# Two gated linear-attention branches, gated merge, output projection and squared-ReLU MLP

A Trainium2 kernel in raw Bass, and a series of changes to it. Each change is traced through the code, then its result is given.

The step projects the input through weight slabs streamed by the sync queue, runs four GLA heads and eight HGRN head pairs, merges the two branches, and finishes with an output projection and a squared-ReLU MLP. Each slab `(m, par)` is cut into four units: ACT rounds the weights into `w_hi`, DVE stores the remainder in `w_lo`, and PE accumulates both into `acc[par]`. Between the units of one head or pair the engines interleave the previous one's tail, passing scores, outputs and states through four `spare` PSUM banks. Each bank has a numbered sequence of fills per head, guarded by `full[bank]` and `free[bank]`. Monotonic semaphores such as `mm_done`, `level_ready`, `guess_made`, `on_made` and `on_hi` order everything else, and `me.link` orders dependent instructions on one engine.

## The inputs

The reference program's inputs, by name, type and shape:

~~~text
x_prompt: float32 [1, 256, 2048]
x_sample: float32 [8, 8, 2048]
state_gla: float32 [1, 8, 4, 256, 512]
state_hgrn: float32 [1, 8, 16, 128, 128]
norm_mix: float32 [1, 2048]
w_in: float32 [1, 2048, 18448]
w_gate2: float32 [1, 16, 1024]
b_gate2: float32 [1, 1024]
gla_norm: float32 [1, 512]
hg_norm: float32 [1, 128]
hg_lower_bound: float32 [2, 2048]
w_branch_a: float32 [1, 2048, 2048]
w_branch_b: float32 [1, 2048, 2048]
w_out: float32 [1, 2048, 2048]
norm_mlp: float32 [1, 2048]
w_up: float32 [1, 2048, 8192]
w_down: float32 [1, 8192, 2048]
norm_final: float32 [2048]
~~~

## The kernel

This version passes the check below. Parts that the changes do not touch are left out, as marked.

~~~python
from contextlib import ExitStack, contextmanager
import concourse.bass as bass
from concourse import mybir
ALU = mybir.AluOpType
ACT = mybir.ActivationFunctionType
F32 = mybir.dt.float32
F32R = mybir.dt.float32r
U8 = mybir.dt.uint8
P = 128
D = 2048
KT = D // P
NPR = 256
SB, SL = 8, 8
NSM = SB * SL
T = NPR + NSM
HA, DKA, DVA = 4, 256, 512
HB = 16
HPAIRS = HB // 2
RANK = 16
FF = 4 * D
EPS = 1e-6
GATE_NORM = 16.0
W2 = 256
NS2 = D // W2
UNITS = 4
UK = KT // UNITS
QUARTERS = FF // D
SCRATCH = 9836
LEVELS = 8
C_QA, C_KA, C_VA, C_GR = 0, 1024, 2048, 4096
C_RA = C_GR + RANK
C_QB, C_FB, C_IB, C_RB, C_MA, C_MB = (C_RA + D * (1 + n) for n in range(6))
M_GLA, M_MA = 0, 3 * HA
M_HG = M_MA + NS2
M_MB = M_HG + 2 * HPAIRS
M_OUT = M_MB + NS2
M_UP = M_OUT + NS2 // 2
M_DOWN = M_UP + NS2 // 2
M_Q = NS2
V_MIX, V_MLP, V_FIN, V_LB0, V_LB1, V_BG, V_GA, V_GB = 0, 16, 32, 48, 64, 80, 88, 92
V_N = 93
GLA, HG = 0, 1
FILLS0 = (1, 0, 0, 0)
FILLS = ((10, 4, 13, 13), (7, 5, 5, 5))
def per(phase, n, gla, hg, k):
    return n * gla + k if phase == GLA else n * hg + (HA * gla + k)
def fills(bank, phase, n, k):
    return per(phase, n, FILLS[0][bank], FILLS[1][bank], k + FILLS0[bank])
def wait_from(eng, sem, value):
    if not isinstance(value, int) or value > 0:
        eng.wait_ge(sem, value)
class Tally:
    def __init__(self, eng, sem):
        self.eng, self.sem, self.before, self.here = eng, sem, 0, 0
    def link(self, ins, wait=None):
        ins.then_inc(self.sem, 1)
        self.here += 1
        if wait is None:
            self.eng.wait_ge(self.sem, self.before + self.here)
        else:
            wait(self.eng, self.sem, self.before + self.here)
# ... lines 62 to 69 left out
def gated_merge_step(nc, x_t, state_gla, state_hgrn, vectors, w_in, w_gate2, w_branch_a, w_branch_b, w_out,
# ... lines 71 to 73 left out
    with ctx:
        def sb(name, shape, dt=F32):
            return ctx.enter_context(nc.sbuf_tensor(name, shape, dt))
        def sem(name):
            return ctx.enter_context(nc.semaphore(name))
# ... lines 79 to 98 left out
        AT_Q = 2 * T
        AT_K = AT_Q + 2 * T
        AT_G = AT_K + 2 * T
        AT_TOT = AT_G + 2 * T
        AT_V = AT_TOT + 2 * 310
        AT_SC = AT_V + 2 * T
        AT_U = AT_SC + 2 * 448
        AT_PS = AT_U + 4096
        AT_KTOK = AT_PS + 2 * P
# ... lines 108 to 136 left out
        def pair_guess(n):
            return b_lo[:, bass.ds(2 * n, 2), :]
# ... lines 139 to 146 left out
        TOT_AT = (None, 0, 160, 240, 280, 296, 304, 308)
        TOT_N = (T, 160, 80, 40, 16, 8, 4, 2)
        def tot(level):
            return g if level == 0 else tots[:, :, TOT_AT[level]:TOT_AT[level] + TOT_N[level]]
        def halves(v, level):
            if len(v.shape) == 3:
                return v.rearrange("p j (n h b) -> p j n h b", h=2, b=1 << level)
            return v.rearrange("p (n h b) -> p n h b", h=2, b=1 << level)
        def own_tot(j, b):
            at = TOT_AT[3] + NPR // SL + b
            return tots[:, j, at:at + 1]
        acc = [ctx.enter_context(nc.psum_tensor(f"acc{n}", [P, 2, 512], F32)) for n in range(2)]
        spare = [ctx.enter_context(nc.psum_tensor(f"spare{n}", [P, 512], F32)) for n in range(4)]
# ... lines 160 to 208 left out
        LATE = fills(0, HG, HPAIRS, 0)
        block = ctx.enter_context(nc.Block())
        def was_read(eng, bank, phase, n, fill, apart=False):
            if apart:
                wait_apart(eng, free[bank], fills(bank, phase, n, fill) + 1)
            else:
                eng.wait_ge(free[bank], fills(bank, phase, n, fill) + 1)
        def slab_done(eng, m, par):
            eng.wait_ge(mm_done, 8 * m + (4 * par + 4))
        def slab_read(eng, m, par):
            eng.wait_ge(acc_free[par], m + 1)
        def wait_apart(eng, sem, value):
            eng.wait_ge(sem, value)
            if not isinstance(value, int):
                eng.sem_inc(went_on[eng.engine], 1)
        def level_bank(phase, level):
            bank, fill = ((0, 0), (2, 0), (3, 0), (0, 1), (1, 1), (0, 2), (1, 2), (0, 3))[level]
            return bank, fill + (1 if phase == GLA and bank == 0 else 0)
        STATES_FILL = (((2, 4), (3, 4)), ((0, 6), (1, 4)))
        V_FILL, K_FILL = (1, 1), (3, 2)
        def score_fill(phase, n):
            bank, fill = level_bank(phase, LEVELS - 1)
            return bank, phase, n, fill
        def after(m, par):
            return (m, 1) if par == 0 else (m + 1, 0)
        @block.sync
        def _(sp):
# ... lines 236 to 240 left out
            def slab(m, par, weights, row, col):
                for half in range(2):
                    slot = 2 * par + half
                    if not isinstance(m, int) or m >= 1:
                        wait_apart(sp, lo_made, 8 * m + (4 * par + 2 * half + 2 - 8))
                    src = weights[bass.ds(row + half * (D // 2), D // 2), bass.ds(col, W2)]
                    sp.dma_start(raw[:, slot, :, :], src.rearrange("(k p) n -> p k n", p=P))\
# ... lines 248 to 290 left out
        def _(pool):
            def own_rows(dst, src, b):
                return pool.tensor_scalar(dst, src, own[:, b:b + 1], 1.0, ALU.mult, ALU.mult)
            def gate_weights(h):
                pool.dma_start(wg[:], w_gate2[:, bass.ds(DKA * h, DKA)]).then_inc(wg_in, 16)
            def gla_states(h, last=False):
# ... lines 297 to 301 left out
                def rows(b):
                    if b >= 2:
                        wait_apart(pool, full[3], fills(3, GLA, h, 4 + b - 2) + 1)
                    own_rows(k_own[0:NSM, b % 2, 0:DKA], k_tok[0:NSM, 2, :], b).then_inc(k_own_made, 1)
                for b in range(4):
                    load(b)
# ... lines 308 to 318 left out
                if not last:
                    wait_apart(pool, full[1], fills(1, GLA, h, 0) + 1)
                    gate_weights(h + 1)
                was_read(pool, 3, GLA, h, 12, apart=True)
                dst = gla_prompt[bass.ds(h, 1)].rearrange("h (j p) v -> p (h j) v", p=P)
                pool.dma_start(dst, ps_gla).then_inc(ps_out, 16)
            def hgrn_states(n, first):
                if first:
                    pool.wait_ge(heads_ready, HA)
                for j in range(2):
                    wait_apart(pool, st_out[j], 16 * per(HG, n, 2, 1, 0))
                    src = state_hgrn[:, bass.ds(2 * n + j, 1)].rearrange("b h k v -> k (b h) v")
                    pool.dma_start(st_hg[:, j], src).then_inc(st_in[j], 16)
                was_read(pool, 3, HG, n, K_FILL[HG], apart=True)
                wait_apart(pool, full[3], fills(3, HG, n, 3) + 1)
                for c in range(4):
                    j, half = 1 - c // 2, c % 2
                    if c >= 2:
                        bank, fill = STATES_FILL[1][half]
                        wait_apart(pool, full[bank], fills(bank, HG, n, fill) + 1)
                    for b in range(4):
                        ins = own_rows(k_own[0:NSM, half, b * P:(b + 1) * P],
                                       k_tok[0:NSM, 2, j * P:(j + 1) * P], 4 * half + b)
                    ins.then_inc(k_own_made, 1)
                was_read(pool, 0, HG, n, 5, apart=True)
                pool.dma_start(hgrn_prompt[bass.ds(2 * n, 2)].rearrange("h k v -> k h v"), ps_hg)\
                    .then_inc(ps_out, 16)
                for j in (1, 0):
                    was_read(pool, (3, 1)[j], HG, n, 4, apart=True)
                    dst = hgrn_sample[:, bass.ds(2 * n + j, 1)].rearrange("b h k v -> k (b h) v")
                    pool.dma_start(dst, st_hg[:, j]).then_inc(st_out[j], 16)
            pool.wait_ge(consts_in, 16 * 5)
            gate_weights(0)
            pool.wait_ge(h_ready, 4)
# ... lines 353 to 357 left out
            with pool.Fori(1, HPAIRS) as n:
                hgrn_states(n, False)
            pool.wait_ge(heads_ready, HA + HPAIRS)
            for j in range(2):
                pool.wait_ge(st_out[j], 16 * per(HG, HPAIRS, 2, 1, 0))
            for j in range(2, 4):
                pool.wait_ge(st_out[j], 16 * 2 * HA)
            pool.wait_ge(ps_out, 16 * (HA + HPAIRS))
            pool.dma_start(x_res, x_t.rearrange("(k p) t -> p k t", p=P)).then_inc(x_res_in, 16)
        @block.tensor
        def _(pe):
            def unit(m, par, u, hi, lo, blocks=2):
# ... lines 370 to 380 left out
                ins.then_inc(mm_done, 1)
            def empty(bank, phase, n, fill):
                wait_from(pe, free[bank], fills(bank, phase, n, fill))
            def small(out, lhs, rhs, start=True, stop=True):
                return pe.matmul(out, lhs, rhs, start=start, stop=stop, skip_group_check=True)
            def scores(phase, n, level):
                pe.wait_ge(level_ready, per(phase, n, LEVELS, LEVELS, level + 1))
                first_bank, fill = level_bank(phase, level)
                heads = 2 if phase == HG else 1
# ... lines 390 to 436 left out
            def gla_turn_v(h, c):
                slab_read(pe, M_GLA + 3 * h + 1 + c, 1 - c)
                turn(v_t, GLA, h, V_FILL[GLA] + c)
            def gla_turn_k(h):
                pe.wait_ge(k_final, h + 1)
                turn(k, GLA, h, K_FILL[GLA])
# ... lines 443 to 463 left out
            def prompt_out(out, phase, h, v):
                cols = slice(v * P, (v + 1) * P)
                small(out[:, 0:NPR], v_tok[phase][:, 0, cols], sc[:, h, 0:NPR], True, False)
                return small(out[:, P:NPR], v_tok[phase][:, 1, cols], sc[:, h, NPR:NPR + P], False, True)
            def gla_prompt_out(h, v):
                empty(0, GLA, h, 5 + v)
                prompt_out(spare[0], GLA, 0, v).then_inc(full[0], 1)
# ... lines 471 to 526 left out
            def hgrn_out(n):
                was_read(pe, 3, HG, n, V_FILL[HG])
                was_read(pe, *score_fill(HG, n))
                for j in range(2):
                    pe.wait_ge(st_in[j], 16 * per(HG, n, 2, 1, 1))
                    empty(j, HG, n, 4 - j)
                    out = spare[j]
                    prompt_out(out, HG, j, j)
                    small(out[:, NPR:T], v_tok[HG][0:NSM, 2, j * P:(j + 1) * P], sc[0:NSM, j, 384:448], False, False)
                    for b in range(SB):
                        at = slice(NPR + b * SL, NPR + (b + 1) * SL)
                        ins = small(out[:, at], st_hg[:, j, b, :], q[:, j, at], False, b == SB - 1)
                    ins.then_inc(full[j], 1)
            def hgrn_squares(n):
                for j in range(2):
                    was_read(pe, j, HG, n, 4 - j)
                    empty(2 + j, HG, n, 3)
                    small(spare[2 + j][:, 0:T], ones[:], sq[HG][:, j, :]).then_inc(full[2 + j], 1)
            def hgrn_prompt_states(n):
                empty(0, HG, n, 5)
                for j in range(2):
                    for tt in range(2):
                        cols = slice(j * P, (j + 1) * P)
                        ins = small(spare[0][:, cols], k_tok[:, tt, cols], v_tok[HG][:, tt, cols], tt == 0, tt == 1)
                ins.then_inc(full[0], 1)
            def hgrn_states(n, j):
                for half in range(2):
                    bank, fill = STATES_FILL[j][half]
                    pe.wait_ge(k_own_made, per(HG, n, 8, 4, 2 * (1 - j) + half + 1))
                    empty(bank, HG, n, fill)
                    for b in range(4):
                        ins = small(spare[bank][:, b * P:(b + 1) * P], k_own[0:NSM, half, b * P:(b + 1) * P],
                                    v_tok[HG][0:NSM, 2, j * P:(j + 1) * P])
                    ins.then_inc(full[bank], 1)
            def hgrn_tail(n, slot):
                if slot == 0:
                    scores(HG, n, 7)
                elif slot == 1:
                    pe.wait_ge(k_final, HA + 1 + n)
                    turn(k, HG, n, K_FILL[HG])
                elif slot == 2:
                    hgrn_out(n)
                elif slot == 3:
                    hgrn_squares(n)
                elif slot == 4:
                    hgrn_prompt_states(n)
                elif slot < 7:
                    hgrn_states(n, 6 - slot)
            def hgrn_pair(n, tail):
                m = M_HG + 2 * n
                for u in range(UNITS):
                    unit(m, 1, u, a_hi, a_lo)
                    if tail:
                        hgrn_tail(n - 1, u)
                for u in range(UNITS):
                    unit(m + 1, 0, u, a_hi, a_lo)
                    if tail:
                        hgrn_tail(n - 1, 4 + u)
                for u in range(UNITS):
                    unit(m + 1, 1, u, a_hi, a_lo)
                    if u > 0:
                        scores(HG, n, u - 1)
                for u in range(UNITS):
                    unit(m + 2, 0, u, a_hi, a_lo)
                    scores(HG, n, 3 + u)
                    if u == 2:
                        slab_read(pe, m + 1, 1)
                        turn(v_t, HG, n, V_FILL[HG])
# ... lines 595 to 604 left out
            def merge_b(n, tail):
# ... lines 606 to 609 left out
                for u in range(UNITS):
                    pe.wait_ge(heads_ready, HA + 2 * (u + 1))
                    unit(M_MB + n + 1, 0, u, b_hi, b_lo)
                    if tail:
                        hgrn_tail(HPAIRS - 1, 4 + u)
            def sum_squares(value, fill):
                pe.wait_ge(sq_summed, value)
                pe.wait_ge(free[0], fill)
# ... lines 618 to 629 left out
            def down(c):
                with pe.Fori(0, NS2 // 2) as n:
                    for u in range(UNITS):
                        pe.wait_ge(hid_ready, c * NS2 + 2 * (u + 1) + 1)
                        unit(M_DOWN + M_Q * c + n, 1, u, a_hi, a_lo)
                    for u in range(UNITS):
                        unit(M_DOWN + M_Q * c + n + 1, 0, u, a_hi, a_lo)
# ... lines 637 to 674 left out
        def _(act):
            me = Tally(act, act_self)
            def split(m, par, u):
                slot = 2 * par + u // 2
                if not isinstance(m, int) or m + par > 0:
                    act.wait_ge(mm_done, 8 * m + (4 * par + u - 3))
                act.wait_ge(raw_in[slot], 16 * (m + 1))
                act.activation(w_hi[:, u, :, :], raw[:, slot, (u % 2) * UK:(u % 2 + 1) * UK, :], ACT.Copy)\
                   .then_inc(hi_made, 1)
            def filled(bank, phase, n, fill):
                act.wait_ge(full[bank], fills(bank, phase, n, fill) + 1)
            def slab_out(m, par, out, func, scale=1.0, release=True):
                slab_done(act, m, par)
                ins = act.activation(out, acc[par][:, :, 0:T], func, scale=scale)
                ins.then_inc(acc_free[par] if release else sig_made, 1)
            def from_turned(dst, at, phase, n, fill):
                for j in range(2):
                    filled(2 + j, phase, n, fill)
                    cols = slice(at + j * P, at + (j + 1) * P)
                    act.activation(dst[:, 0:2, cols], spare[2 + j][:, 0:NPR].rearrange("p (a b) -> p a b", b=P),
                                   ACT.Copy)
                    act.activation(dst[0:NSM, 2, cols], spare[2 + j][0:NSM, NPR:NPR + P], ACT.Copy)\
                       .then_inc(free[2 + j], 1)
            def inverse_root(mean_square, out, log):
                me.link(act.activation(log, mean_square, ACT.Ln), wait_apart)
                act.activation(out, log, ACT.Exp, scale=-0.5).then_inc(guess_made, 1)
            def head_hi(phase, n, tiles):
                act.wait_ge(on_made, per(phase, n, 1, 1, 1))
                act.activation(b_hi[:, tiles, :], o_sb[phase], ACT.Copy).then_inc(on_hi, 1)
            def gla_tail(h, slot):
                if slot == 2:
                    filled(1, GLA, h, 3)
                    ins = act.activation(o_sb[GLA][:, :, NPR:T],
                                         spare[1][:, 0:4 * NSM].rearrange("p (v t) -> p v t", v=4), ACT.Copy)
                    ins.then_inc(free[1], 1)
                    was_read(act, 1, GLA, h, 3)
                    filled(3, GLA, h, 11)
                    act.activation(sq[GLA], o_sb[GLA], ACT.Square).then_inc(sq_made, 1)
                if slot == 3:
                    was_read(act, 0, GLA, h, 9)
                    inverse_root(norm[:, 0, :], guess, guess)
                if slot == 4:
                    wait_from(act, ps_out, 16 * h)
                    for j in range(2):
                        filled(2 + j, GLA, h, 12)
                        act.activation(ps_gla[:, j, :], spare[2 + j][:, :], ACT.Copy).then_inc(free[2 + j], 1)
            def gla_gate(h):
                wait_from(act, level_ready, LEVELS * h)
                for j in range(2):
                    filled(j, GLA, h, 0)
                    act.activation(g[:, j, :], spare[j][:, 0:T], ACT.Identity,
                                   bias=vec[:, bass.ds(2 * h + (V_BG + j), 1)]).then_inc(free[j], 1)
                was_read(act, 1, GLA, h, 0)
                me.link(act.activation(q_raw, g, ACT.Abs))
                me.link(act.activation(q_raw, q_raw, ACT.Exp, scale=-1.0))
                act.activation(q_raw, q_raw, ACT.Ln, bias=1.0).then_inc(soft_made, 1)
                act.wait_ge(log_made, h + 1)
                act.activation(g, g, ACT.Exp, scale=1.0 / GATE_NORM).then_inc(g_made, 1)
            def gla_head(h, tail):
                m = M_GLA + 3 * h
# ... lines 735 to 742 left out
                        gla_tail(h - 1, 4)
                    if u == 1:
                        gla_gate(h)
                slab_out(m + 1, 0, q_raw, ACT.Copy, scale=DKA ** -0.5)
                for u in range(UNITS):
                    split(m + 2, 0, u)
                    if tail and u == 1:
                        head_hi(GLA, h - 1, bass.ds(4 * h - 4, 4))
                wait_from(act, norm_used, h)
                slab_out(m + 1, 1, v_t, ACT.Copy)
                for u in range(UNITS):
                    split(m + 2, 1, u)
                    if u == 2:
# ... lines 756 to 765 left out
                for u in range(UNITS):
                    split(m + 3, 1, u)
                    filled(0, GLA, h, 5 + u)
                    act.activation(o_sb[GLA][:, u, 0:NPR], spare[0][:, 0:NPR], ACT.Copy).then_inc(free[0], 1)
                slab_out(m + 3, 0, r_sb[GLA][:, 2:4, :], ACT.Sigmoid, release=False)
            def hgrn_tail(n, slot):
                if slot == 1:
                    from_turned(k_tok, 0, HG, n, K_FILL[HG])
                if slot == 2:
                    for j in range(2):
                        filled(j, HG, n, 4 - j)
                        act.activation(o_sb[HG][:, j, :], spare[j][:, 0:T], ACT.Copy)
                        act.activation(sq[HG][:, j, :], spare[j][:, 0:T], ACT.Square).then_inc(free[j], 1)
                if slot == 3:
                    was_read(act, 3, HG, n, 3)
                    act.wait_ge(level_ready, per(HG, n, LEVELS, LEVELS, LEVELS))
                    inverse_root(norm, pair_guess(n), g)
                if slot == 4:
                    act.wait_ge(ps_out, 16 * per(HG, n, 1, 1, 0))
                    filled(0, HG, n, 5)
                    act.activation(ps_hg, spare[0][:, 0:2 * P].rearrange("p (j v) -> p j v", j=2), ACT.Copy)\
                       .then_inc(free[0], 1)
            def hgrn_pair(n, tail):
                m = M_HG + 2 * n
                for u in range(UNITS):
                    split(m + 1, 0, u)
                    if tail:
                        hgrn_tail(n - 1, u)
                act.wait_ge(level_ready, per(HG, n, LEVELS, LEVELS, 0))
                if tail:
                    act.wait_ge(guess_made, per(HG, n, 1, 1, 1))
                slab_out(m, 1, g, ACT.Sigmoid)
                for u in range(UNITS):
                    split(m + 1, 1, u)
                    if tail:
                        hgrn_tail(n - 1, 4 + u)
                act.wait_ge(norm_used, per(HG, n, 1, 1, 0))
                slab_out(m + 1, 0, v_t, ACT.Sigmoid, release=False)
                for u in range(UNITS):
                    split(m + 2, 0, u)
                    if tail and u == 1:
                        head_hi(HG, n - 1, bass.ds(2 * n - 2, 2))
                slab_read(act, m + 1, 0)
                slab_out(m + 1, 1, v_t, ACT.Copy)
                for u in range(UNITS):
                    split(m + 2, 1, u)
                    if u == 2:
                        from_turned(v_tok[HG], 0, HG, n, V_FILL[HG])
                act.wait_ge(heads_ready, per(HG, n, 1, 1, 0))
                slab_out(m + 2, 0, r_sb[HG], ACT.Sigmoid, release=False)
            def merged_to_hi(c):
                act.wait_ge(merged, 2 * c + 2)
                act.activation(a_hi[:, 4 * c:4 * c + 4, :], m_sb[:, 4 * c:4 * c + 4, :], ACT.Copy)\
                   .then_inc(merged_hi, 1)
# ... lines 820 to 847 left out
            def squares(m, par, tile, index, clears):
                wait_apart(act, acc_free[par], m + 1)
                wait_apart(act, sq_summed, index + clears)
                act.activation(sq_new, m_sb[:, bass.ds(tile, 2), :], ACT.Square).then_inc(res_sq, 1)
# ... lines 852 to 858 left out
            def up_end(m, par, index, c):
                act.wait_ge(hid_ready, c * NS2 + index + 1)
                slab_read(act, m, par)
                me.link(act.activation(hid_f, hid_t, ACT.Square))
                act.activation(a_hi[:, bass.ds(2 * index, 2), :], hid_f, ACT.Copy).then_inc(hid_hi, 1)
            def up_pair(n, c, first=False):
                m = M_UP + M_Q * c + n
                for u in range(UNITS):
                    split(m + 1, 0, u)
                    if first and u == 2:
                        act.wait_ge(free[0], LATE + 1)
                        inverse_root(norm[:, 0, :], guess, guess)
                up_end(m, 1, 2 * n, c)
                for u in range(UNITS):
                    split(m + 1, 1, u)
                up_end(m + 1, 0, 2 * n + 1, c)
            def up(c):
                with me.loop(0, NS2 // 2, 2) as n:
                    up_pair(n, c)
            def down(n, c, last, end):
                m = M_DOWN + M_Q * c + n
                for u in range(UNITS):
                    split(m + 1, 0, u)
                if last:
                    squares(m, 1, 4 * n, 2 * n + NS2, 2)
                for u in range(UNITS):
                    if not end:
                        split(m + 1, 1, u)
                if last:
                    squares(m + 1, 0, 4 * n + 2, 2 * n + (NS2 + 1), 2)
# ... lines 889 to 891 left out
                    act.wait_ge(sq_in_read, c - 1)
                act.activation(sq_in[:, 4 * (c % 2):4 * (c % 2) + 4, :], m_sb[:, 4 * c:4 * c + 4, :], ACT.Square)\
                   .then_inc(sq_in_made, 1)
            for u in range(UNITS):
                split(0, 0, u)
            act.wait_ge(free[0], 1)
            inverse_root(norm[:, 0, :], guess, guess)
            for c in range(4):
                act.wait_ge(h_made, c + 1)
                act.activation(a_hi[:, 4 * c:4 * c + 4, :], m_sb[:, 4 * c:4 * c + 4, :], ACT.Copy).then_inc(h_hi, 1)
            act.wait_ge(lb_max, 1)
            act.activation(soft[:, 0:2, :], soft[:, 0:2, :], ACT.Exp).then_inc(lb_exp, 1)
            for u in range(UNITS):
                split(0, 1, u)
# ... lines 906 to 936 left out
                    down(n, c, False, False)
            up(QUARTERS - 1)
            with act.Fori(0, NS2 // 2 - 1) as n:
                down(n, QUARTERS - 1, True, False)
            down(NS2 // 2 - 1, QUARTERS - 1, True, True)
            act.wait_ge(free[0], LATE + 2)
            inverse_root(norm[:, 0, :], guess, guess)
        @block.vector
        def _(dve):
            me = Tally(dve, dve_self)
            def split(m, par, u):
                slot = 2 * par + u // 2
                if not isinstance(m, int) or m + par > 0:
                    dve.wait_ge(mm_done, 8 * m + (4 * par + u - 3))
                dve.wait_ge(hi_made, 8 * m + (4 * par + u + 1))
                dve.tensor_tensor(w_lo[:, u, :, :], raw[:, slot, (u % 2) * UK:(u % 2 + 1) * UK, :],
                                  w_hi[:, u, :, :].bitcast(F32), ALU.subtract).then_inc(lo_made, 1)
            def filled(bank, phase, n, fill):
                dve.wait_ge(full[bank], fills(bank, phase, n, fill) + 1)
            def mean(out, bank, count):
                return dve.tensor_scalar(out, spare[bank][:, 0:T], 1.0 / count, EPS, ALU.mult, ALU.add)
            def block_decays():
                for level in range(1, LEVELS):
                    n = TOT_N[level]
                    pairs = tot(level - 1)[:, :, 0:2 * n].rearrange("p j (n h) -> p j n h", h=2)
                    me.link(dve.tensor_tensor(tot(level), pairs[:, :, :, 0], pairs[:, :, :, 1], ALU.mult))
            def level(phase, n, lv):
                heads = 2 if phase == HG else 1
                bank, fill = level_bank(phase, lv)
                for h in range(heads):
                    src = spare[h] if lv == 0 else spare[bank]
                    if lv == 0 or h == 0:
                        at = h if lv == 0 else bank
                        wait_apart(dve, full[at], fills(at, phase, n, fill) + 1)
                    at = T if lv == 0 else 160 * h
                    if lv == 0:
                        for rows, col, to in ((P, 0, 0), (P, P, NPR), (NSM, NPR, NPR + P)):
                            ins = dve.copy_predicated(sc[0:rows, h, to:to + rows], masks[0:rows, 0:rows],
                                                      src[0:rows, col:col + rows])
                        me.link(ins, wait_apart)
                    if lv < 6:
                        mask = masks[:, P + 64 * lv:P + 64 * (lv + 1)]
                        for tt, (rows, size) in enumerate(((P, 64), (P, 64), (NSM, 32))[:3 if lv < 3 else 2]):
                            to = (0, NPR, NPR + P)[tt]
                            out = halves(sc[0:rows, h, to:to + 2 * size], lv)[:, :, 1, :]
                            ins = dve.copy_predicated(
                                out, mask[0:rows, 0:size].rearrange("p (n b) -> p n b", b=1 << lv),
                                src[0:rows, at + 64 * tt:at + 64 * tt + size]
                                .rearrange("p (n b) -> p n b", b=1 << lv))
                    elif lv == 6:
                        for tt in range(2):
                            ins = dve.tensor_copy(sc[0:64, h, NPR * tt + 64:NPR * tt + P],
                                                  src[0:64, at + 64 * tt:at + 64 * (tt + 1)])
                    else:
                        ins = dve.tensor_copy(sc[:, h, P:NPR], src[:, at:at + P])
                    if lv == 0 and heads == 2:
                        ins.then_inc(free[h], 1)
                if not (lv == 0 and heads == 2):
                    ins.then_inc(free[bank], 1)
                end = T if lv < 3 else NPR
                pairs = tot(lv)[:, :, 0:end >> lv].rearrange("p j (n h) -> p j n h", h=2)
                shape = [P, 2, end >> (lv + 1), 1 << lv]
                second = halves(q[:, :, 0:end], lv)[:, :, :, 1, :]
                first = halves(k[:, :, 0:end], lv)[:, :, :, 0, :]
                if lv < LEVELS - 1:
                    dve.tensor_tensor(second, second, pairs[:, :, :, 0:1].to_broadcast(shape), ALU.mult)
                dve.tensor_tensor(first, first, pairs[:, :, :, 1:2].to_broadcast(shape), ALU.mult)\
                   .then_inc(level_ready if lv < LEVELS - 1 else k_final, 1)
            def refine(mean_square, first, guesses):
                dve.wait_ge(guess_made, guesses)
                me.link(dve.tensor_tensor(mean_square, mean_square, first, ALU.mult))
                me.link(dve.scalar_tensor_tensor(out=mean_square, in0=mean_square, scalar=-0.5, in1=first,
                                                 op0=ALU.mult, op1=ALU.mult))
                me.link(dve.scalar_tensor_tensor(out=mean_square, in0=mean_square, scalar=1.5, in1=first,
                                                 op0=ALU.add, op1=ALU.mult))
            def head_norm(phase, n):
                used = norm[:, 0, :] if phase == GLA else norm
                refine(used, guess if phase == GLA else pair_guess(n).bitcast(F32), per(phase, n, 1, 1, 2))
                o = o_sb[phase]
                if phase == GLA:
                    for v in range(4):
                        ins = dve.scalar_tensor_tensor(out=o[:, v, :], in0=o[:, v, :], in1=used,
                                                       scalar=vec[:, V_GA + v:V_GA + v + 1], op0=ALU.mult,
                                                       op1=ALU.mult)
                else:
                    ins = dve.scalar_tensor_tensor(out=o, in0=o, scalar=vec[:, V_GB:V_GB + 1], in1=used,
                                                   op0=ALU.mult, op1=ALU.mult)
                ins.then_inc(norm_used, 1)
            def head_gate(phase, n):
                dve.wait_ge(norm_used, per(phase, n, 1, 1, 1))
                if phase == GLA:
                    slab_read(dve, M_GLA + 3 * n + 3, 0)
                else:
                    slab_read(dve, M_HG + 2 * n + 2, 0)
                o = o_sb[phase]
                dve.tensor_tensor(o, o, r_sb[phase], ALU.mult).then_inc(on_made, 1)
            def head_lo(phase, n, tiles):
                dve.wait_ge(on_hi, per(phase, n, 1, 1, 1))
                dve.tensor_tensor(b_lo[:, tiles, :], o_sb[phase], b_hi[:, tiles, :].bitcast(F32), ALU.subtract)\
                   .then_inc(heads_ready, 1)
            def swish(m, par, out, sig, sig_count):
                dve.wait_ge(sig_made, sig_count)
                dve.tensor_tensor(out, acc[par][:, :, 0:T], sig, ALU.mult).then_inc(acc_free[par], 1)
            def gla_state(h, b):
                for j in range(2):
                    filled(2 + j, GLA, h, 4 + b)
                    st = st_gla[b % 4][:, j, :]
                    dve.scalar_tensor_tensor(out=st, in0=st, scalar=own_tot(j, b), in1=spare[2 + j][:, :],
                                             op0=ALU.mult, op1=ALU.add).then_inc(free[2 + j], 1)
            def gla_tail(h, slot):
                if slot < 3:
                    gla_state(h, 5 + slot)
                if slot == 3:
                    filled(0, GLA, h, 9)
                    mean(norm[:, 0, :], 0, DVA).then_inc(free[0], 1)
                if slot == 4:
                    head_norm(GLA, h)
            def gla_head(h, tail):
# ... lines 1055 to 1072 left out
                slab_read(dve, m + 1, 0)
                dve.tensor_tensor(q, q_raw, g, ALU.mult).then_inc(level_ready, 1)
                for u in range(UNITS):
                    split(m + 2, 0, u)
                    if u > 0:
                        level(GLA, h, u - 1)
                    if tail and u == 2:
                        head_lo(GLA, h - 1, bass.ds(4 * h - 4, 4))
                for u in range(UNITS):
                    split(m + 2, 1, u)
                    level(GLA, h, 3 + u)
                for u in range(UNITS):
                    split(m + 3, 0, u)
# ... lines 1086 to 1094 left out
            def keep_own_decays():
                at = TOT_AT[3] + NPR // SL
                me.link(dve.tensor_copy(own_decays[:], tots[:, :, at:at + SB]))
            def hgrn_tail(n, slot):
                if slot == 0:
                    level(HG, n, 7)
                if slot == 3:
                    for j in range(2):
                        filled(2 + j, HG, n, 3)
                        mean(norm[:, j, :], 2 + j, P).then_inc(free[2 + j], 1)
                if slot == 4:
                    head_norm(HG, n)
            def hgrn_states(n, j):
                for half in range(2):
                    bank, fill = STATES_FILL[j][half]
                    filled(bank, HG, n, fill)
                    for b in range(4):
                        st, at = st_hg[:, j, 4 * half + b, :], 4 * half + b
                        ins = dve.scalar_tensor_tensor(out=st, in0=st, scalar=own_decays[:, j, at:at + 1],
                                                       in1=spare[bank][:, b * P:(b + 1) * P],
                                                       op0=ALU.mult, op1=ALU.add)
                    ins.then_inc(free[bank], 1)
            def hgrn_pair(n, tail):
                m = M_HG + 2 * n
                for u in range(UNITS):
                    split(m + 1, 0, u)
                    if tail:
                        hgrn_tail(n - 1, u)
                dve.wait_ge(full[3], fills(3, HG, n - 1, K_FILL[HG]) + 1 if tail
                            else fills(3, GLA, HA - 1, K_FILL[GLA]) + 1)
                slab_read(dve, m, 1)
                for j in range(2):
                    ins = dve.tensor_scalar(g[:, j, :], g[:, j, :], one_lb[:, bass.ds(2 * n + j, 1)],
                                            lb[:, bass.ds(2 * n + j, 1)], ALU.mult, ALU.add)
                me.link(ins)
                dve.tensor_scalar(k, g, -1.0, 1.0, ALU.mult, ALU.add)
                for u in range(UNITS):
                    split(m + 1, 1, u)
                    if tail:
                        hgrn_tail(n - 1, 4 + u)
                    if u == 1:
                        if tail:
                            keep_own_decays()
                        block_decays()
                    if tail and u == 2:
                        hgrn_states(n - 1, 1)
                swish(m + 1, 0, q_raw, v_t, per(HG, n, 2, 2, 1))
                slab_read(dve, m + 1, 0)
                dve.tensor_tensor(q, q_raw, g, ALU.mult).then_inc(level_ready, 1)
                if tail:
                    hgrn_states(n - 1, 0)
                for u in range(UNITS):
                    split(m + 2, 0, u)
                    if tail and u == 0:
                        head_gate(HG, n - 1)
                    if u > 0:
                        level(HG, n, u - 1)
                    if tail and u == 2:
                        head_lo(HG, n - 1, bass.ds(2 * n - 2, 2))
                for u in range(UNITS):
                    split(m + 2, 1, u)
                    level(HG, n, 3 + u)
                swish(m + 2, 0, r_sb[HG], r_sb[HG], per(HG, n, 2, 2, 2))
            def merge_a(n, tail):
# ... lines 1159 to 1177 left out
            def merged_to_lo(c):
                at = slice(4 * c, 4 * c + 4)
                dve.wait_ge(merged_hi, c + 1)
                dve.tensor_tensor(a_lo[:, at, :], m_sb[:, at, :], a_hi[:, at, :].bitcast(F32), ALU.subtract)\
                   .then_inc(merged_ready, 1)
            def merge_b(n, tail, last=False):
# ... lines 1184 to 1187 left out
                for u in range(UNITS):
# ... lines 1189 to 1191 left out
                    if tail:
                        hgrn_tail(HPAIRS - 1, 4 + u)
                    if tail and u == 0:
                        head_gate(HG, HPAIRS - 1)
                    if tail and u == 1:
                        head_lo(HG, HPAIRS - 1, bass.ds(2 * HPAIRS - 2, 2))
                    if tail and u >= 2:
                        hgrn_states(HPAIRS - 1, 3 - u)
                    if last and u < UNITS - 1:
                        merged_to_lo(u)
                slab_read(dve, M_MB + n, 1)
                slab_done(dve, M_MB + n + 1, 0)
                dve.tensor_tensor(gate, acc[0][:, :, 0:T], gate, ALU.mult).then_inc(acc_free[0], 1)
                slab_read(dve, M_MB + n + 1, 0)
                tile = m_sb[:, bass.ds(2 * n, 2), :]
                dve.tensor_tensor(tile, tile, gate, ALU.add).then_inc(merged, 1)
            def add_squares(index, clears):
                dve.wait_ge(res_sq, index + 1)
                dve.wait_ge(sq_summed, index + clears)
                dve.tensor_tensor(sq_sum, sq_sum, sq_new, ALU.add).then_inc(sq_summed, 1)
            def out_end(m, par, index):
                slab_done(dve, m, par)
                dve.tensor_tensor(m_sb[:, bass.ds(2 * index, 2), :], acc[par][:, :, 0:T],
                                  x_res[:, bass.ds(2 * index, 2), :], ALU.add).then_inc(acc_free[par], 1)
                dve.wait_ge(res_hi, index + 1)
                for j in range(2):
# ... lines 1218 to 1224 left out
            def up_end(m, par, index, c):
                slab_done(dve, m, par)
                dve.scalar_tensor_tensor(out=hid_t, in0=acc[par][:, :, 0:T], scalar=0.0,
                                         in1=norm[:, 0:1, :].to_broadcast([P, 2, T]), op0=ALU.max,
                                         op1=ALU.mult).then_inc(acc_free[par], 1)
                dve.wait_ge(hid_hi, c * NS2 + index + 1)
                at = bass.ds(2 * index, 2)
                dve.tensor_tensor(a_lo[:, at, :], hid_f, a_hi[:, at, :].bitcast(F32), ALU.subtract)\
                   .then_inc(hid_ready, 1)
# ... lines 1234 to 1244 left out
            def up(c):
                with dve.Fori(0, NS2 // 2) as n:
                    up_pair(n, c)
# ... lines 1248 to 1252 left out
            def down(n, c, last, end):
                m = M_DOWN + M_Q * c + n
                for u in range(UNITS):
                    split(m + 1, 0, u)
                down_end(m, 1, 4 * n)
                if last:
                    add_squares(2 * n + NS2, 2)
                for u in range(UNITS):
                    if not end:
                        split(m + 1, 1, u)
                down_end(m + 1, 0, 4 * n + 2)
                if last:
                    add_squares(2 * n + (NS2 + 1), 2)
# ... lines 1266 to 1350 left out
def kernel(**inputs):
# ... lines 1352 to 1379 left out
    args = [nc.dram_tensor(name, v.shape, mybir.dt.from_np(v.dtype), kind="ExternalInput").ap()
            for name, v in arrays.items()]
    args += [nc.dram_tensor(name, shape, F32, kind="ExternalOutput").ap() for name, shape in outs.items()]
# ... lines 1383 to 1389 left out
~~~

## The check

Each version is built for the chip and then run in the instruction-level simulator with its race detector on. The run must end, and the outputs must be finite and agree with the reference within bounds. A version can fail by a data race (a PSUM bank conflict among them), a semaphore race, a deadlock, NaN or inf, wrong values, a read of memory that it has not written, or a refusal by the build. The simulator fills memory that was never written with NaN and refuses most reads of bytes that still belong to an earlier tile.

## Change 1, to the kernel above

~~~diff
--- before.py
+++ after.py
@@ -224,7 +224,6 @@
         def level_bank(phase, level):
             bank, fill = ((0, 0), (2, 0), (3, 0), (0, 1), (1, 1), (0, 2), (1, 2), (0, 3))[level]
             return bank, fill + (1 if phase == GLA and bank == 0 else 0)
-        STATES_FILL = (((2, 4), (3, 4)), ((0, 6), (1, 4)))
         V_FILL, K_FILL = (1, 1), (3, 2)
         def score_fill(phase, n):
             bank, fill = level_bank(phase, LEVELS - 1)
@@ -332,18 +331,16 @@
                 was_read(pool, 3, HG, n, K_FILL[HG], apart=True)
                 wait_apart(pool, full[3], fills(3, HG, n, 3) + 1)
                 for c in range(4):
-                    j, half = 1 - c // 2, c % 2
                     if c >= 2:
-                        bank, fill = STATES_FILL[1][half]
-                        wait_apart(pool, full[bank], fills(bank, HG, n, fill) + 1)
+                        wait_apart(pool, full[c], fills(c, HG, n, 4) + 1)
                     for b in range(4):
-                        ins = own_rows(k_own[0:NSM, half, b * P:(b + 1) * P],
-                                       k_tok[0:NSM, 2, j * P:(j + 1) * P], 4 * half + b)
+                        ins = own_rows(k_own[0:NSM, c % 2, b * P:(b + 1) * P],
+                                       k_tok[0:NSM, 2, (c // 2) * P:(c // 2 + 1) * P], 4 * (c % 2) + b)
                     ins.then_inc(k_own_made, 1)
                 was_read(pool, 0, HG, n, 5, apart=True)
                 pool.dma_start(hgrn_prompt[bass.ds(2 * n, 2)].rearrange("h k v -> k h v"), ps_hg)\
                     .then_inc(ps_out, 16)
-                for j in (1, 0):
+                for j in range(2):
                     was_read(pool, (3, 1)[j], HG, n, 4, apart=True)
                     dst = hgrn_sample[:, bass.ds(2 * n + j, 1)].rearrange("b h k v -> k (b h) v")
                     pool.dma_start(dst, st_hg[:, j]).then_inc(st_out[j], 16)
@@ -551,8 +548,8 @@
                 ins.then_inc(full[0], 1)
             def hgrn_states(n, j):
                 for half in range(2):
-                    bank, fill = STATES_FILL[j][half]
-                    pe.wait_ge(k_own_made, per(HG, n, 8, 4, 2 * (1 - j) + half + 1))
+                    bank, fill = ((2 + half, 4), (half, (6, 4)[half]))[j]
+                    pe.wait_ge(k_own_made, per(HG, n, 8, 4, 2 * j + half + 1))
                     empty(bank, HG, n, fill)
                     for b in range(4):
                         ins = small(spare[bank][:, b * P:(b + 1) * P], k_own[0:NSM, half, b * P:(b + 1) * P],
@@ -571,7 +568,7 @@
                 elif slot == 4:
                     hgrn_prompt_states(n)
                 elif slot < 7:
-                    hgrn_states(n, 6 - slot)
+                    hgrn_states(n, slot - 5)
             def hgrn_pair(n, tail):
                 m = M_HG + 2 * n
                 for u in range(UNITS):
@@ -746,7 +743,7 @@
                 slab_out(m + 1, 0, q_raw, ACT.Copy, scale=DKA ** -0.5)
                 for u in range(UNITS):
                     split(m + 2, 0, u)
-                    if tail and u == 1:
+                    if tail and u == 0:
                         head_hi(GLA, h - 1, bass.ds(4 * h - 4, 4))
                 wait_from(act, norm_used, h)
                 slab_out(m + 1, 1, v_t, ACT.Copy)
@@ -803,7 +800,7 @@
                 slab_out(m + 1, 0, v_t, ACT.Sigmoid, release=False)
                 for u in range(UNITS):
                     split(m + 2, 0, u)
-                    if tail and u == 1:
+                    if tail and u == 0:
                         head_hi(HG, n - 1, bass.ds(2 * n - 2, 2))
                 slab_read(act, m + 1, 0)
                 slab_out(m + 1, 1, v_t, ACT.Copy)
@@ -1104,16 +1101,18 @@
                         mean(norm[:, j, :], 2 + j, P).then_inc(free[2 + j], 1)
                 if slot == 4:
                     head_norm(HG, n)
-            def hgrn_states(n, j):
-                for half in range(2):
-                    bank, fill = STATES_FILL[j][half]
-                    filled(bank, HG, n, fill)
-                    for b in range(4):
-                        st, at = st_hg[:, j, 4 * half + b, :], 4 * half + b
-                        ins = dve.scalar_tensor_tensor(out=st, in0=st, scalar=own_decays[:, j, at:at + 1],
-                                                       in1=spare[bank][:, b * P:(b + 1) * P],
-                                                       op0=ALU.mult, op1=ALU.add)
-                    ins.then_inc(free[bank], 1)
+                if slot in (6, 7):
+                    j = slot - 6
+                    for half in range(2):
+                        bank, fill = ((2 + half, 4), (half, (6, 4)[half]))[j]
+                        filled(bank, HG, n, fill)
+                        for b in range(4):
+                            st = st_hg[:, j, 4 * half + b, :]
+                            at = 4 * half + b
+                            ins = dve.scalar_tensor_tensor(out=st, in0=st, scalar=own_decays[:, j, at:at + 1],
+                                                           in1=spare[bank][:, b * P:(b + 1) * P],
+                                                           op0=ALU.mult, op1=ALU.add)
+                        ins.then_inc(free[bank], 1)
             def hgrn_pair(n, tail):
                 m = M_HG + 2 * n
                 for u in range(UNITS):
@@ -1136,20 +1135,16 @@
                         if tail:
                             keep_own_decays()
                         block_decays()
-                    if tail and u == 2:
-                        hgrn_states(n - 1, 1)
                 swish(m + 1, 0, q_raw, v_t, per(HG, n, 2, 2, 1))
                 slab_read(dve, m + 1, 0)
                 dve.tensor_tensor(q, q_raw, g, ALU.mult).then_inc(level_ready, 1)
-                if tail:
-                    hgrn_states(n - 1, 0)
                 for u in range(UNITS):
                     split(m + 2, 0, u)
                     if tail and u == 0:
                         head_gate(HG, n - 1)
                     if u > 0:
                         level(HG, n, u - 1)
-                    if tail and u == 2:
+                    if tail and u == 1:
                         head_lo(HG, n - 1, bass.ds(2 * n - 2, 2))
                 for u in range(UNITS):
                     split(m + 2, 1, u)
@@ -1195,8 +1190,6 @@
                         head_gate(HG, HPAIRS - 1)
                     if tail and u == 1:
                         head_lo(HG, HPAIRS - 1, bass.ds(2 * HPAIRS - 2, 2))
-                    if tail and u >= 2:
-                        hgrn_states(HPAIRS - 1, 3 - u)
                     if last and u < UNITS - 1:
                         merged_to_lo(u)
                 slab_read(dve, M_MB + n, 1)
~~~

The HGRN sample states are now built with `j=0` before `j=1`, DVE's updates move into `hgrn_tail` slots 6 and 7, and `head_hi` and HGRN `head_lo` run one unit earlier. Two things are to be checked: whether Pool, PE and DVE agree on each state's bank, fill and `k_own_made` count, and whether `head_hi` at `u == 0` waits only for an `on_made` that DVE can reach.

Pool builds `k_own` for c = 0 to 3 as `j` = c // 2, half c % 2, with one `k_own_made` each. PE waits for `per(HG, n, 8, 4, 2 * j + half + 1)`, which is 32 + 4n + c + 1. PE's slots 5 and 6 give `j` 0 and 1: banks 2 and 3 at fill 4, then bank 0 at 6 and bank 1 at 4. DVE's slots 6 and 7 use the same tuple. Within a pair, Pool reuses a half only after `full[2]` or `full[3]` at fill 4, raised by the matmuls that read it; the next pair's builds stand behind `free[1]` at fill 4. PE's slot 6 needs banks freed by ACT's slots 4 and 2, not by DVE's states. The three engines agree without a circle.

In HGRN, DVE's `split(m + 2, 0, 0)` needs the `hi_made` that ACT raises just before `head_hi`. `head_gate(HG, n - 1)` follows and raises `on_made` to n + 4, the awaited count.

In GLA, DVE's lines from `slab_read(dve, m + 1, 0)` to `head_lo` contain no `head_gate`, yet the kernel's `head_lo` needs `on_made` through `on_hi`. So `head_gate` stands ahead of that loop, and both waits are reachable.

Verdict: it passes the check.

Result: the version passed the check.

## Change 2, to the kernel above

~~~diff
--- before.py
+++ after.py
@@ -746,7 +746,7 @@
                 slab_out(m + 1, 0, q_raw, ACT.Copy, scale=DKA ** -0.5)
                 for u in range(UNITS):
                     split(m + 2, 0, u)
-                    if tail and u == 1:
+                    if tail and u == 0:
                         head_hi(GLA, h - 1, bass.ds(4 * h - 4, 4))
                 wait_from(act, norm_used, h)
                 slab_out(m + 1, 1, v_t, ACT.Copy)
@@ -803,7 +803,7 @@
                 slab_out(m + 1, 0, v_t, ACT.Sigmoid, release=False)
                 for u in range(UNITS):
                     split(m + 2, 0, u)
-                    if tail and u == 1:
+                    if tail and u == 0:
                         head_hi(HG, n - 1, bass.ds(2 * n - 2, 2))
                 slab_read(act, m + 1, 0)
                 slab_out(m + 1, 1, v_t, ACT.Copy)
~~~

ACT's `head_hi` calls in `gla_head` and `hgrn_pair` move from after the second split of slab `(m + 2, 0)` to after the first. Two things are to be checked: whether DVE can reach the `head_gate` that raises `on_made` using only ACT work issued before `head_hi`, and whether the `b_hi` tiles that `head_hi` writes have no pending PE reader at that point.

In HGRN, ACT's `split(m + 2, 0, 0)` raises `hi_made` to 8(m + 2) + 1, and `head_hi` then waits for `on_made` n + 4. DVE's `split(m + 2, 0, 0)` needs that `hi_made` and an `mm_done` that ACT's split has already seen. `head_gate(HG, n - 1)` is next; its `norm_used` and `acc_free[0]` come from DVE's own earlier `head_norm` and `swish`.

In GLA, DVE has no `head_gate` between `slab_read(dve, m + 1, 0)` and `head_lo` at `u == 2`, which needs `on_made` through `on_hi`. In the passing kernel it therefore precedes the loop. The one ACT step now behind `head_hi`, `split(m + 2, 0, 1)`, feeds a DVE split inside that loop. Both counts are reachable.

For `b_hi`, GLA's m + 2 is at most 11 and merge slabs start at `M_MA` = 12. In HGRN, m + 2 is at least 24, so ACT has seen `mm_done` 189, past the 164 that closes slab (20, 0). `merge_b` reads behind `heads_ready`, raised after `on_hi`. No reader is pending.

Verdict: it passes the check.

Result: the version passed the check.

## Change 3, on top of change 1

~~~diff
--- before.py
+++ after.py
@@ -789,8 +789,6 @@
                     if tail:
                         hgrn_tail(n - 1, u)
                 act.wait_ge(level_ready, per(HG, n, LEVELS, LEVELS, 0))
-                if tail:
-                    act.wait_ge(guess_made, per(HG, n, 1, 1, 1))
                 slab_out(m, 1, g, ACT.Sigmoid)
                 for u in range(UNITS):
                     split(m + 1, 1, u)
@@ -1073,7 +1071,7 @@
                     split(m + 2, 0, u)
                     if u > 0:
                         level(GLA, h, u - 1)
-                    if tail and u == 2:
+                    if tail and u == 1:
                         head_lo(GLA, h - 1, bass.ds(4 * h - 4, 4))
                 for u in range(UNITS):
                     split(m + 2, 1, u)
~~~

ACT's `guess_made` wait before the sigmoid into `g` is removed from `hgrn_pair`, and GLA's `head_lo` on DVE moves to `u == 1`. Two things are to be checked: whether the `Exp` in `inverse_root` has finished reading `g` before `slab_out(m, 1, g, ...)` overwrites it, and whether the `on_hi` that `head_lo` awaits comes from ACT work not held behind DVE's later splits.

At `u == 3`, ACT's `hgrn_tail(n - 1, 3)` calls `inverse_root(norm, pair_guess(n), g)`. `Ln` writes `g` and `me.link` waits for it; `Exp` then reads `g` and increments only `guess_made`. The next ACT instruction is the sigmoid into `g`, behind two waits. `level_ready` 8n + 32 equals the value already awaited before `Ln`. `mm_done` 8m + 8 comes from `unit(m, 1, 3)`, which PE issues before `hgrn_squares(n - 1)`, the source of the `norm` that `Ln` reads. Neither depends on `Exp`. The Trainium skill's PSUM page calls ScalarE's queue strict FIFO, which is not a counted completion, so the overwrite of `g` is unordered against the read.

In GLA, DVE's `head_lo` now follows `split(m + 2, 0, 1)` and waits for `on_hi` h. ACT issues `head_hi` before its own second split, whose `hi_made` DVE's second split has already needed. So `on_hi` is not held behind later DVE splits.

The race on `g` remains, from n = 1. What is broken is the detector's rule; no skill page names this same-engine overwrite as harmful on a chip.

Verdict: it fails with a data race.

Result: the version failed with a data race.

~~~text
RaceCondition: Single-core race (core 0)
WRITE(s_sb) without proper synchronization with prior op READ(s_sb) which is Activation instruction #366, but this WRITE is only synchronized with Activation instructions through #365.
Prior Instruction I-7130 : ACT Activation out=[dt.float32r@b_lo_set:R[Activation_tmp_7128][[5120, 128], [1, 640]]] in=[dt.float32@s_sb_set+1920:[[9836, 128], [1, 640]], 0, -0.5, 0] func=ActivationFunctionType.Exp  update:S[guess_made]++1
Current Instruction I-7143 : ACT Activation wait:S[mm_done]>=R[Activation_tmp_7140] out=[dt.float32@s_sb_set+1920:[[9836, 128], [1, 640]]] in=[dt.float32@acc1_set:[[1024, 128], [512, 2], [1, 320]], 0, 1, 0] func=ActivationFunctionType.Sigmoid  update:S[acc_free1]++1
~~~

## Change 4, on top of change 1

~~~diff
--- before.py
+++ after.py
@@ -743,7 +743,7 @@
                 slab_out(m + 1, 0, q_raw, ACT.Copy, scale=DKA ** -0.5)
                 for u in range(UNITS):
                     split(m + 2, 0, u)
-                    if tail and u == 0:
+                    if tail and u == 1:
                         head_hi(GLA, h - 1, bass.ds(4 * h - 4, 4))
                 wait_from(act, norm_used, h)
                 slab_out(m + 1, 1, v_t, ACT.Copy)
@@ -800,7 +800,7 @@
                 slab_out(m + 1, 0, v_t, ACT.Sigmoid, release=False)
                 for u in range(UNITS):
                     split(m + 2, 0, u)
-                    if tail and u == 0:
+                    if tail and u == 1:
                         head_hi(HG, n - 1, bass.ds(2 * n - 2, 2))
                 slab_read(act, m + 1, 0)
                 slab_out(m + 1, 1, v_t, ACT.Copy)
@@ -1073,7 +1073,7 @@
                     split(m + 2, 0, u)
                     if u > 0:
                         level(GLA, h, u - 1)
-                    if tail and u == 2:
+                    if tail and u == 1:
                         head_lo(GLA, h - 1, bass.ds(4 * h - 4, 4))
                 for u in range(UNITS):
                     split(m + 2, 1, u)
~~~

ACT's `head_hi` moves back to `u == 1` in both phases, and GLA's `head_lo` on DVE moves from `u == 2` to `u == 1`. Two things are to be checked: whether `on_hi` can arrive while DVE waits in `head_lo` at `u == 1`, and whether the `on_made` that `head_hi` awaits is raised by a `head_gate` that DVE has issued before that wait.

At `u == 1` DVE runs `split(m + 2, 0, 1)`, level 0 and then `head_lo`, which waits for `on_hi` h in GLA and n + 4 in HGRN. That split needs `hi_made` 8(m + 2) + 2, raised by ACT's `split(m + 2, 0, 1)`. `head_hi` comes directly behind that split in ACT's queue, and its only wait is on `on_made`. The DVE steps held back in GLA, the third split and level 1, are not among `head_hi`'s needs. So `on_hi` arrives.

In HGRN, `head_gate(HG, n - 1)` stands at `u == 0`, one unit ahead of `head_lo`. It waits for `norm_used` n + 4 and `acc_free[0]` m + 1, both raised by DVE's own earlier `head_norm` and `swish`.

In GLA, DVE's lines from `slab_read(dve, m + 1, 0)` to the old `head_lo` at `u == 2` contain no `head_gate`. That `head_lo` already needed `on_made` through `on_hi`, so in a version that ends `head_gate` is issued before the loop, ahead of `u == 1` too. Both phases raise `on_made` before DVE waits.

Verdict: it passes the check.

Result: the version passed the check.

## Change 5, on top of change 1

~~~diff
--- before.py
+++ after.py
@@ -1073,7 +1073,7 @@
                     split(m + 2, 0, u)
                     if u > 0:
                         level(GLA, h, u - 1)
-                    if tail and u == 2:
+                    if tail and u == 1:
                         head_lo(GLA, h - 1, bass.ds(4 * h - 4, 4))
                 for u in range(UNITS):
                     split(m + 2, 1, u)
~~~

GLA's `head_lo` on DVE moves from the third unit of slab `(m + 2, 0)` to the second. Two things are to be checked: whether ACT's `head_hi` at `u == 0` raises `on_hi` without needing DVE work placed after `head_lo`, and whether the `b_lo` tiles and `o_sb[GLA]` are free to be written and still valid to be read at the earlier point.

ACT's `head_hi(GLA, h - 1, ...)` stands right after `split(m + 2, 0, 0)` and waits only for `on_made` h. DVE's lines from `slab_read(dve, m + 1, 0)` to the old `head_lo` at `u == 2` contain no `head_gate`. In the version it starts from, that `head_lo` needed `on_made` through `on_hi`, so `head_gate` is issued ahead of the loop. At `u == 1` DVE's split has already needed the `hi_made` of ACT's second split, which ACT issues after `head_hi`. Nothing behind `head_lo` on DVE is required for `on_hi`.

`head_lo` reads `o_sb[GLA]`, last written by `head_gate`. The `on_hi` wait covers that write, because `head_hi` waited for `on_made` first. The steps it now precedes are `split(m + 2, 0, 2)`, on `raw`, `w_hi` and `w_lo`, and `level(GLA, h, 1)`, on `spare`, `masks`, `sc`, `q`, `k` and `tots`; neither names `b_lo` or `o_sb`.

The merge slabs start at `M_MA` = 12, while m + 2 is at most 11 here. The `b_lo` tiles are free and the source is valid.

Verdict: it passes the check.

Result: the version passed the check.

## Change 6, to the kernel above

~~~diff
--- before.py
+++ after.py
@@ -792,8 +792,6 @@
                     if tail:
                         hgrn_tail(n - 1, u)
                 act.wait_ge(level_ready, per(HG, n, LEVELS, LEVELS, 0))
-                if tail:
-                    act.wait_ge(guess_made, per(HG, n, 1, 1, 1))
                 slab_out(m, 1, g, ACT.Sigmoid)
                 for u in range(UNITS):
                     split(m + 1, 1, u)
~~~

ACT's wait on `guess_made` before the sigmoid that writes `g` is removed from `hgrn_pair`. Two things are to be checked: whether the `level_ready` and `slab_done` waits that remain order DVE's reads of `g` before `slab_out(m, 1, g, ...)`, and whether the `Exp` in `inverse_root`, which reads its logarithm from `g`, is ordered before that same write.

`per(HG, n, LEVELS, LEVELS, 0)` is 8n + 32. DVE raises `level_ready` eight times per pair: once with the product into `q`, then in `level` for lv 0 to 6. Its reads of `g` for `k`, in `block_decays`, in that product and in level 0 through `tot(0)` all precede the last of pair n - 1's eight. The remaining waits order DVE's reads.

`inverse_root(norm, pair_guess(n), g)` runs in `hgrn_tail(n - 1, 3)`, after the last `split(m + 1, 0, u)`. `me.link` waits for `Ln`, which writes `g`; `Exp` reads `g` and increments only `guess_made`. Its caller already waited for `level_ready` 8n + 32. `slab_done(act, m, 1)` waits for `mm_done` 8m + 8, from `unit(m, 1, 3)`, which PE issues before `hgrn_squares(n - 1)` yields the sums from which DVE makes the mean squares for `Ln`. Neither wait follows from `Exp`.

The sigmoid overwrites `g` with `Ln` known complete but not `Exp`. Strict FIFO, which the Trainium skill's PSUM page states for ScalarE, is no counted completion. The detector's rule is broken from n = 1; no skill page names this same-engine overwrite as harmful on a chip.

Verdict: it fails with a data race.

Result: the version failed with a data race.

~~~text
RaceCondition: Single-core race (core 0)
WRITE(s_sb) without proper synchronization with prior op READ(s_sb) which is Activation instruction #366, but this WRITE is only synchronized with Activation instructions through #365.
Prior Instruction I-7132 : ACT Activation out=[dt.float32r@b_lo_set:R[Activation_tmp_7130][[5120, 128], [1, 640]]] in=[dt.float32@s_sb_set+1920:[[9836, 128], [1, 640]], 0, -0.5, 0] func=ActivationFunctionType.Exp  update:S[guess_made]++1
Current Instruction I-7145 : ACT Activation wait:S[mm_done]>=R[Activation_tmp_7142] out=[dt.float32@s_sb_set+1920:[[9836, 128], [1, 640]]] in=[dt.float32@acc1_set:[[1024, 128], [512, 2], [1, 320]], 0, 1, 0] func=ActivationFunctionType.Sigmoid  update:S[acc_free1]++1
~~~
